# A change to a kernel

A Trainium2 kernel in Tile. Each change is traced through the code before it is run; then its result is given, and at the end why.

## The inputs

From the reference program:

~~~python
D_MODEL = 1024
BATCH = 1
SEQ = 512
DEPTH = 2
GRID_W = 64
HEAD_DIM = D_MODEL // 16
Q_BLOCK = 128
RMS_EPS = 1e-6
NEG_INF = -1e30
NA_HEADS = 4
NA_WIN_H = 8
NA_WIN_W = 16
DIFF_HEADS = 4
DIFF_QK_DIM = HEAD_DIM // 2
DIFF_V_DIM = HEAD_DIM
GQA_Q_HEADS = 4
GQA_KV_HEADS = 2
AXIAL_THETA = 10000.0
DIL_HEADS = 4
DIL_PAIRS = ((128, 1), (512, 4), (2048, 16))
ROPE_THETA = 500000.0
ROPE_FRACTION = 4
D_FF = ((8 * D_MODEL // 3 + 255) // 256) * 256
NA_W = NA_HEADS * HEAD_DIM
DIFF_QK_W = DIFF_HEADS * 2 * DIFF_QK_DIM
DIFF_V_W = DIFF_HEADS * DIFF_V_DIM
GQA_Q_W = GQA_Q_HEADS * HEAD_DIM
GQA_KV_W = GQA_KV_HEADS * HEAD_DIM
DIL_W = DIL_HEADS * HEAD_DIM
IN_SIZES = (NA_W, NA_W, NA_W, DIFF_QK_W, DIFF_QK_W, DIFF_V_W, GQA_Q_W, GQA_KV_W, GQA_KV_W, DIL_W, DIL_W, DIL_W)
IN_WIDTH = sum(IN_SIZES)
MIX_WIDTH = NA_W + DIFF_V_W + GQA_Q_W + DIL_W
kernel_name = 'hybrid_parallel_head_encoder'
~~~

The reference program's inputs, by name, type and shape:

~~~text
x: float32 [1, 512, 1024]
ffn1_norm: float32 [2, 1024]
ffn1_w_gate: float32 [2, 1024, 2816]
ffn1_w_up: float32 [2, 1024, 2816]
ffn1_w_down: float32 [2, 2816, 1024]
mix_norm: float32 [2, 1024]
w_in: float32 [2, 1024, 2816]
w_out: float32 [2, 1024, 1024]
na_q_norm: float32 [2, 64]
na_k_norm: float32 [2, 64]
na_rel_bias: float32 [2, 4, 15, 31]
diff_q_norm: float32 [2, 32]
diff_k_norm: float32 [2, 32]
diff_lambda_q1: float32 [2, 32]
diff_lambda_k1: float32 [2, 32]
diff_lambda_q2: float32 [2, 32]
diff_lambda_k2: float32 [2, 32]
diff_out_norm: float32 [2, 64]
gqa_q_norm: float32 [2, 64]
gqa_k_norm: float32 [2, 64]
dil_q_norm: float32 [2, 64]
dil_k_norm: float32 [2, 64]
ffn2_norm: float32 [2, 1024]
ffn2_w_gate: float32 [2, 1024, 2816]
ffn2_w_up: float32 [2, 1024, 2816]
ffn2_w_down: float32 [2, 2816, 1024]
~~~

## The kernel

This version passes the check below.

~~~python
import math
from contextlib import ExitStack
import numpy as np
import concourse.bass as bass
import concourse.tile as tile
from concourse import mybir
from concourse._compat import with_exitstack
F32 = mybir.dt.float32
F32R = mybir.dt.float32r
AF = mybir.ActivationFunctionType
ALU = mybir.AluOpType
AX = mybir.AxisListType
P = 128
D = 1024
S = 512
DEPTH = 2
F = 2816
NDC = D // P
EPS = 1e-6
BIG = 1e30
GRID_W = 64
RAW = 3
PIECES = 6
AHEAD = 4
NA, DF, GQ, DL = range(4)
ORDER = (NA, DF, DL, GQ)
ENDS = (1.0, 0.9, 0.97, 1.0)
WEIGHTS = (2.6, 4.0, 3.5, 3.5)
C_COLS = {}
_at = 0
for _n, _w in (
    ("ident", 128), ("hd", 2),
    ("dlc", 32), ("dls", 32), ("dfc", 16), ("dfs", 16), ("gqc", 128), ("gqs", 128),
    ("nam", 48), ("na0", 32), ("na3", 32), ("dl", 2048),
):
    C_COLS[_n] = (_at, _w)
    _at += _w
C_WIDTH = _at
C_STAY = C_COLS["dl"][0]
def constants():
    f = np.float32
    c = np.zeros((P, C_WIDTH), f)
    def put(name, a):
        at, w = C_COLS[name]
        c[:, at:at + w] = np.asarray(a, f).reshape(P, w)
    p = np.arange(P)
    put("ident", np.eye(P))
    put("hd", (p[:, None] // 64 == np.arange(2)[None, :]) / 64.0)
    pos = (np.arange(4)[:, None] * 16 + (p // 16) * GRID_W + p % 16).reshape(-1)
    delta = (pos[None, :] - pos[:, None]).reshape(4, P, S).transpose(1, 0, 2)
    n = np.zeros(delta.shape)
    for window, dil in ((128, 1), (512, 4), (2048, 16)):
        side = (window // 2) // dil
        n += (delta % dil == 0) & (np.abs(delta) <= side * dil)
    put("dl", np.where(n > 0, -np.log(np.maximum(n, 1.0)), BIG))
    def rope(pos, dim, theta):
        e = np.arange(0, dim, 2, dtype=f) / f(dim)
        inv = (f(1.0) / np.power(f(theta), e)).astype(f)
        ang = (pos.astype(f)[:, None] * inv[None, :]).astype(f)
        tiles = lambda a: a.astype(f).reshape(4, P, dim // 2).transpose(1, 0, 2)
        return tiles(np.cos(ang)), tiles(np.sin(ang))
    for name, dim in (("dl", 16), ("df", 8)):
        cs, sn = rope(pos, dim, 500000.0)
        put(name + "c", cs)
        put(name + "s", sn)
    rows, cols = rope(pos // GRID_W, 32, 10000.0), rope(pos % GRID_W, 32, 10000.0)
    for i, name in enumerate(("gqc", "gqs")):
        put(name, np.stack([rows[i], cols[i]], axis=1))
    for name, blk, first, width in (("nam", 1, 0, 48), ("na0", 0, 0, 32), ("na3", 3, 32, 32)):
        q = 16 * blk + p % 16
        lo = np.clip(q - 8, 0, 48)
        k = first + np.arange(width)
        inside = (k[None, :] >= lo[:, None]) & (k[None, :] < lo[:, None] + 16)
        put(name, np.where(inside, 0.0, BIG))
    return c
V_COLS = {}
_at = 0
for _n, _w in (
    ("na_q_norm", 64), ("na_k_norm", 64), ("diff_q_norm", 32), ("diff_k_norm", 32),
    ("gqa_q_norm", 64), ("gqa_k_norm", 64), ("dil_q_norm", 64), ("dil_k_norm", 64),
    ("diff_lambda_q1", 32), ("diff_lambda_k1", 32), ("diff_lambda_q2", 32), ("diff_lambda_k2", 32),
):
    V_COLS[_n] = (_at, _w)
    _at += _w
V_WIDTH = _at
class Step:
    def __init__(self, cost, go, src=None, aside=False, ahead=AHEAD):
        self.cost, self.go, self.src, self.aside, self.ahead = cost, go, src, aside, ahead
def weave(mains, fills, ends):
    out, at, prev = [], 0, 0
    placed = []
    for main, fill, end in zip(mains, fills, ends):
        upto = at + end * sum(x.cost for x in main)
        total = sum(x.cost for x in fill)
        done = 0
        for x in fill:
            placed.append((prev + (done + x.cost / 2) / total * (upto - prev), x))
            done += x.cost
        prev = upto
        at += sum(x.cost for x in main)
    at = 0
    for x in (x for main in mains for x in main):
        out.append(x)
        at += x.cost
        while placed and placed[0][0] <= at:
            out.append(placed.pop(0)[1])
    return out + [x for _, x in placed]
@with_exitstack
def encoder(ctx: ExitStack, tc: tile.TileContext, a: dict, out: bass.AP):
    nc = tc.nc
    PS = bass.MemoryType.PSUM
    pool = lambda name, bufs=1, **kw: ctx.enter_context(tc.tile_pool(name=name, bufs=bufs, **kw))
    cp = pool("cp")
    xp = pool("xp")
    wp = pool("wp")
    pp = pool("pp", 6)
    tp = pool("tp")
    ps = pool("ps", 1, space=PS)
    def psum(kind):
        return ps.tile([P, 512], F32, tag="ps" + kind, name="ps" + kind, bufs=2)
    pairs = [0]
    def two_banks():
        pairs[0] += 1
        return [psum(k) for k in ("aa", "bb", "cc", "dd")[(pairs[0] - 1) % 4]]
    cst = cp.tile([P, C_STAY], F32, name="cst")
    ident = cst[:, 0:P]
    gcol = cp.tile([P, 3 * DEPTH + 1, NDC], F32, name="gcol")
    ones = cp.tile([P, P], F32, name="ones")
    def C(name):
        at, w = C_COLS[name]
        return cst[:, at:at + w]
    X = [xp.tile([P, S], F32, name=f"X{c}") for c in range(NDC)]
    XH = [xp.tile([P, S], F32R, name=f"XH{c}") for c in range(NDC)]
    XL = [xp.tile([P, S], F32R, name=f"XL{c}") for c in range(NDC)]
    acc = xp.tile([P, S], F32, name="acc")
    def tmp(name, shape=(P, 512), dt=F32):
        return tp.tile(list(shape), dt, tag="t", name=name, bufs=4)
    def tiny(name, n, bufs=4):
        return tp.tile([P, n], F32, tag="y_" + name, name=name, bufs=bufs)
    def split(src, hi, lo, aside=False):
        nc.scalar.copy(hi, src)
        (nc.gpsimd if aside else nc.vector).tensor_tensor(out=lo, in0=src, in1=hi.bitcast(F32), op=ALU.subtract)
    def run(steps):
        pieces = [x.src + (x.aside,) for x in steps if x.src]
        blocks, left = [], {}
        for b, _, _, _ in pieces:
            if id(b) not in left:
                blocks.append(b)
            left[id(b)] = left.get(id(b), 0) + 1
        raws, ready = {}, []
        loaded, held = [0], [0]
        def place(b, tag="raw"):
            raws[id(b)] = wp.tile([P, b.shape[1], b.shape[2]], F32, tag="raw", name="raw", bufs=RAW) if tag == "raw" else \
                tp.tile([P, 4, 256], F32, tag="pt", name="raw0", bufs=4)
            loaded[0] += 1
            held[0] += tag == "raw"
            return raws[id(b)]
        def load():
            while loaded[0] < len(blocks) and held[0] < RAW:
                b = blocks[loaded[0]]
                nc.sync.dma_start(out=place(b), in_=b)
        firsts = [(b, place(b, ("raw", "pt")[i % 2])) for i, b in enumerate(blocks[:4])]
        for c0, c1 in ((0, 1), (1, 2), (2, 4), (4, 6), (6, 8)):
            for c in range(c0, c1):
                nc.sync.dma_start(out=X[c], in_=a["x"][c * P:(c + 1) * P, :])
            for i in range(2):
                b, raw = firsts[2 * (c0 // 4) + i]
                (nc.scalar if c0 == 0 and i == 0 else nc.sync).dma_start(out=raw[:, c0 % 4:c0 % 4 + c1 - c0, :], in_=b[:, c0 % 4:c0 % 4 + c1 - c0, :])
        load()
        used = 0
        for x in steps:
            used += x.src is not None
            while len(ready) < min(len(pieces), used + x.ahead):
                b, k, n, aside = pieces[len(ready)]
                w = raws[id(b)][:, k:k + n, :]
                hi, lo = (wp.tile([P, 2, b.shape[2]], F32R, tag=z, name=z, bufs=PIECES)[:, :n, :] for z in ("hi", "lo"))
                split(w, hi, lo, aside)
                ready.append((hi, lo))
                left[id(b)] -= 1
                if left[id(b)] == 0:
                    held[0] -= all(b is not blocks[i] for i in (1, 3))
                    load()
            if x.src:
                x.go(ready[used - 1])
            else:
                x.go()
    def rows(w, r0, n, c0, m):
        b = w[r0 * P:(r0 + n) * P, c0:c0 + m].rearrange("(c p) f -> p c f", p=P)
        return [(b, k, 2) for k in range(0, n, 2)]
    def mm3(o, lh, ll, rh, rl, start, stop, shared=False):
        nc.tensor.matmul(o, lh, rh, start=start, stop=False, skip_group_check=shared)
        nc.tensor.matmul(o, lh, rl, start=False, stop=False, skip_group_check=shared)
        nc.tensor.matmul(o, ll, rh, start=False, stop=stop, skip_group_check=shared)
    def feed_high(dc, g):
        nc.scalar.activation(out=XH[dc], in_=X[dc], func=AF.Copy, scale=gcol[:, g, dc:dc + 1])
    def feed_low(dc, g):
        gc = gcol[:, g, dc:dc + 1]
        nc.vector.scalar_tensor_tensor(out=XL[dc], in0=X[dc], scalar=gc, in1=XH[dc].bitcast(F32), op0=ALU.mult, op1=ALU.subtract)
    def square(dc):
        if dc == 0:
            nc.scalar.activation(out=acc, in_=X[dc], func=AF.Square)
        else:
            sq = tmp("sq")
            nc.scalar.activation(out=sq, in_=X[dc], func=AF.Square)
            nc.gpsimd.tensor_tensor(out=acc, in0=acc, in1=sq, op=ALU.add)
    def rsqrt_begin(src, n, scale):
        v, y = (tp.tile([P, n], F32, tag=f"rs{k}", name="rs" + k, bufs=3) for k in "vy")
        nc.vector.tensor_scalar(out=v, in0=src, scalar1=scale, scalar2=EPS, op0=ALU.mult, op1=ALU.add)
        nc.scalar.activation(out=y, in_=v, func=AF.Ln)
        nc.scalar.activation(out=y, in_=y, func=AF.Exp, scale=-0.5)
        return v, y
    def rsqrt_end(v, y, s, r=None, wide=None):
        nc.vector.scalar_tensor_tensor(out=s, in0=y, scalar=-0.5, in1=y, op0=ALU.mult, op1=ALU.mult)
        nc.vector.tensor_tensor(out=s, in0=s, in1=v, op=ALU.mult)
        o = y
        if wide is not None:
            nc.vector.tensor_tensor(out=y, in0=y, in1=r, op=ALU.mult)
            o = wide
            s, y = (z.unsqueeze(2).to_broadcast(wide.shape) for z in (s, y))
        nc.vector.scalar_tensor_tensor(out=o, in0=s, scalar=1.5, in1=y, op0=ALU.add, op1=ALU.mult)
        return o
    def rsqrt(src, n, scale):
        v, y = rsqrt_begin(src, n, scale)
        return rsqrt_end(v, y, tp.tile([P, n], F32, tag="rss", name="rss", bufs=2))
    def token_rstd(bank, preload=True):
        if preload:
            nc.scalar.preload_act_table_set("natural_log_exp_and_others")
        vps = psum(bank)
        for t in range(4):
            nc.tensor.matmul(vps[:, t:t + 1], acc[:, t * P:(t + 1) * P], ones[:, 0:1], start=True, stop=True)
        return rsqrt(vps[:, 0:4], 4, 1.0 / D)
    def ffn(l, names, g_next, last, first=False):
        wg, wu, wd = (a[n][l] for n in names)
        st = {}
        steps = []
        def rstd():
            st["y"] = token_rstd("d", not first)
        def spread():
            dg = tmp("dg", (P, 4, P))
            nc.vector.tensor_tensor(
                out=dg, in0=ident.unsqueeze(1).to_broadcast([P, 4, P]),
                in1=st["y"].unsqueeze(2).to_broadcast([P, 4, P]), op=ALU.mult)
            rps = psum("d")
            nc.tensor.matmul(rps, ones, dg.rearrange("p t q -> p (t q)"), start=True, stop=True)
            st["R"] = tp.tile([P, S], F32, tag="rv", name="R", bufs=1)
            nc.scalar.copy(st["R"], rps)
        def up_products(fp, wi, k0, src):
            def go(w):
                hi, lo = w
                if k0 == 0:
                    if (fp, wi) == (0, 0):
                        pairs[0] = 0
                    st[wi] = two_banks()
                for k in range(src[2]):
                    kc = k0 + k
                    for j in range(2):
                        mm3(st[wi][j], hi[:, k, j * P:(j + 1) * P], lo[:, k, j * P:(j + 1) * P],
                            XH[kc], XL[kc], kc == 0, kc == NDC - 1)
                if k0 + src[2] < NDC:
                    return
                if fp == 0:
                    st["late", wi] = lambda banks=st[wi]: finish_up(fp, wi, banks)
                else:
                    finish_up(fp, wi, st[wi])
            return Step(2600, go, src)
        def finish_up(fp, wi, banks):
            for j in range(2):
                if wi == 0:
                    g = st["g", j] = tmp("g")
                    nc.vector.tensor_tensor(out=g, in0=banks[j], in1=st["R"], op=ALU.mult)
                    nc.scalar.activation(out=g, in_=g, func=AF.Silu)
                else:
                    u = tmp("u")
                    nc.vector.tensor_tensor(out=u, in0=banks[j], in1=st["R"], op=ALU.mult)
                    nc.gpsimd.tensor_tensor(out=u, in0=st["g", j], in1=u, op=ALU.mult)
                    st["u", j] = u
            if wi:
                for j in range(2):
                    h = pp.tile([P, S], F32R, tag="ph", name="ph")
                    lo = pp.tile([P, S], F32R, tag="pl", name="pl")
                    split(st["u", j], h, lo)
                    st["p", fp + j] = h, lo
        def down_products(f0, nf, dp, k0, final, src):
            def go(w):
                hi, lo = w
                if final and not last and dp == k0 == 0 and g_next % 3 == 1:
                    pairs[0] = 1
                if k0 == 0:
                    st["d"] = two_banks()
                end = last and final and dp == NDC - 2 and k0 + 2 == nf
                order = [(k, j) for k in range(2) for j in range(2)]
                for k, j in sorted(order, key=lambda kj: kj[1]) if end else order:
                    kc = k0 + k
                    mm3(st["d"][j], hi[:, k, j * P:(j + 1) * P], lo[:, k, j * P:(j + 1) * P],
                        *st["p", f0 + kc], kc == 0, kc == nf - 1)
                if k0 + 2 == nf:
                    for j in range(2):
                        if last and final:
                            r = slice((dp + j) * P, (dp + j + 1) * P)
                            for q in (slice(0, 256), slice(256, 512)) if dp == NDC - 2 else (slice(0, 512),):
                                o = X[dp + j][:, q]
                                nc.vector.scalar_tensor_tensor(
                                    out=o, in0=st["d"][j][:, q], scalar=0.5, in1=o, op0=ALU.mult, op1=ALU.add)
                                (nc.scalar if j else nc.sync).dma_start(out=out[r, q], in_=o)
                            continue
                        nc.vector.scalar_tensor_tensor(
                            out=X[dp + j], in0=st["d"][j], scalar=0.5, in1=X[dp + j], op0=ALU.mult, op1=ALU.add)
                    if final and not last:
                        for j in range(2):
                            feed_high(dp + j, g_next)
                        for j in range(2):
                            feed_low(dp + j, g_next)
                        for j in range(2 if g_next % 3 == 1 else 0):
                            square(dp + j)
            return Step(2600, go, src)
        groups = ((0, 6), (6, 6), (12, 6), (18, 4))
        for gi, (f0, nf) in enumerate(groups):
            for fp in range(f0, f0 + nf, 2):
                for kb in (0, 4):
                    src = [rows((wg, wu)[wi], kb, 4, fp * P, 256) for wi in range(2)]
                    if first and fp == 0:
                        for k, n in ((0, 1), (1, 1), (2, 2)) if kb == 0 else ((0, 2), (2, 2)):
                            steps += [up_products(fp, wi, kb + k, (src[wi][0][0], k, n)) for wi in range(2)]
                    else:
                        steps += [up_products(fp, wi, kb + 2 * i, src[wi][i]) for wi in range(2) for i in range(2)]
            final = gi == len(groups) - 1
            for dp in range(0, NDC, 2):
                src = rows(wd, f0, 4, dp * P, 256) + (rows(wd, f0 + 4, 2, dp * P, 256) if nf == 6 else [])
                steps += [down_products(f0, nf, dp, k0, final, src[k0 // 2]) for k0 in range(0, nf, 2)]
        late = Step(0, lambda: [st["late", wi]() for wi in range(2)])
        if first:
            for x, n in zip(steps, (1, 2, 1, 2, 2, 3, 3)):
                x.ahead = n
            b = [begin(dc) for dc in range(NDC)]
            return (b[:1] + steps[:1] + b[1:2] + steps[1:2] + b[2:4] + steps[2:4] + b[4:6] + steps[4:6] + b[6:] + steps[6:11]
                    + [Step(0, rstd)] + steps[11:12] + [Step(0, spread), late] + steps[12:])
        begun = [y for dc in range(NDC) for y in (steps[dc], Step(0, lambda dc=dc: square(dc)))]
        return begun + steps[8:9] + [Step(0, rstd)] + steps[9:10] + [Step(0, spread), late] + steps[10:]
    def mix(l):
        w_in, w_out = a["w_in"][l], a["w_out"][l]
        lam_init = 0.8 - 0.6 * math.exp(-0.3 * l)
        my = {}
        rt = lambda t: my["r"][:, t:t + 1]
        OUT = [None] * NDC
        G = [{} for _ in range(4)]
        mask = {}
        def V(name):
            at, w = V_COLS[name]
            return my["vec"][:, at:at + w]
        def fetch():
            my["vec"] = tp.tile([P, V_WIDTH], F32, tag="rv", name="vec", bufs=1)
            nc.gpsimd.dma_start(out=my["vec"], in_=a["vectors"][l].unsqueeze(0).to_broadcast([P, V_WIDTH]))
            for h in range(2):
                fetch_bias(h)
        def prepare():
            for n, sc in (("na", -0.125), ("diff", 32 ** -0.5), ("gqa", 0.125), ("dil", -0.125)):
                nc.vector.tensor_scalar(out=V(n + "_q_norm"), in0=V(n + "_q_norm"), scalar1=sc, scalar2=None, op0=ALU.mult)
            lam2 = tiny("lam2", 64, 1)
            at = V_COLS["diff_lambda_q1"][0]
            l4 = my["vec"][:, at:at + 128].rearrange("p (a b d) -> p a b d", a=2, b=2)
            nc.vector.tensor_tensor(out=lam2.rearrange("p (a d) -> p a d", a=2), in0=l4[:, :, 0, :], in1=l4[:, :, 1, :], op=ALU.mult)
            my["ls"] = tiny("ls", 2, 1)
            nc.vector.reduce_sum(out=my["ls"], in_=lam2.rearrange("p (a d) -> p a d", a=2), axis=AX.X)
            my["ogain"] = tiny("ogain", 1, 1)
            nc.vector.tensor_scalar(out=my["ogain"], in0=gcol[:, 3 * DEPTH, l:l + 1], scalar1=1.0 - lam_init, scalar2=None, op0=ALU.mult)
            for h in range(2):
                build_bias(h, ("na0", "na3"))
                build_bias(h, ("nam",))
        def rstd():
            my["r"] = token_rstd("c")
            le = tiny("le", 2, 1)
            nc.scalar.activation(out=le, in_=my["ls"], func=AF.Exp)
            my["nlam"] = tiny("nlam", 1, 1)
            nc.vector.tensor_tensor(out=my["nlam"], in0=le[:, 1:2], in1=le[:, 0:1], op=ALU.subtract)
            nc.vector.tensor_scalar(out=my["nlam"], in0=my["nlam"], scalar1=-lam_init, scalar2=None, op0=ALU.add)
        BIAS = {"na0": (16, 2), "nam": (0, 3), "na3": (0, 2)}
        def fetch_bias(h):
            mask["raw", h] = tp.tile([P, 8, 48], F32, tag="braw", name="braw", bufs=2)
            nc.gpsimd.dma_start(out=mask["raw", h], in_=a["rel_win"][l, h])
        def build_bias(h, names):
            b = tp.tile([P, 512], F32, tag="msk", name="bias", bufs=6)
            at = 0
            for name in names:
                j0, n = BIAS[name]
                for k in range(n):
                    nc.gpsimd.tensor_tensor(
                        out=b[:, at + k * P:at + (k + 1) * P].rearrange("p (r c) -> p r c", c=16),
                        in0=C(name)[:, 16 * k:16 * (k + 1)].unsqueeze(1).to_broadcast([P, 8, 16]),
                        in1=mask["raw", h][:, :, j0 + 16 * k:j0 + 16 * (k + 1)], op=ALU.subtract)
                for t in {"na0": (0,), "nam": (1, 2), "na3": (3,)}[name]:
                    mask[h, t] = b[:, at:at + n * P]
                at += n * P
        def fetch_masks():
            at = C_COLS["dl"][0]
            for t in range(4):
                mask["dl", t] = tp.tile([P, S], F32, tag="msk", name="dl", bufs=6)
                nc.gpsimd.dma_start(out=mask["dl", t], in_=a["consts"][:, at + t * S:at + (t + 1) * S])
        def project(kind, bank):
            st = G[kind]
            d = 32 if kind == DF else 64
            c0 = (0, 768, 1536, 2048)[kind]
            pre = ("na", "diff", "gqa", "dil")[kind]
            nh = 256 // d
            def products(ch, th, part, src):
                def go(w=None):
                    if th == 0 and part == 0:
                        if ch == (1 if kind == GQ else 2):
                            st["vt"] = tp.tile([P, 4, 256], F32, tag="vt", name="vt", bufs=2)
                        if ch < 2:
                            st["x", ch] = tp.tile([P, 4, 256], F32, tag="qk", name="qk", bufs=2)
                            st["ss", ch] = tp.tile([P, 4, nh], F32, tag=f"ss{nh}", name="ss", bufs=2)
                    if w:
                        st["w"] = w
                    if part == 0:
                        st["ac", th] = psum(bank[ch % len(bank)])
                    acs = [st["ac", th][:, 256 * i:256 * (i + 1)] for i in range(2)]
                    hi, lo = st["w"]
                    for k in range(2):
                        kc = 2 * part + k
                        for i in range(2):
                            t = 2 * th + i
                            xh, xl = (x[kc][:, t * P:(t + 1) * P] for x in (XH, XL))
                            mm3(acs[i], xh, xl, hi[:, k], lo[:, k], kc == 0 and i == 0, kc == NDC - 1 and i == 1, True)
                    if part < 3:
                        return
                    if "r" in my:
                        leave(ch, th, acs)
                    else:
                        my["late"] = my.get("late", []) + [lambda: leave(ch, th, acs)]
                return Step(1300, go, src, bank == "a")
            def leave(ch, th, acs):
                put = lambda t, dst, src: nc.scalar.activation(out=dst, in_=src, func=AF.Copy, scale=rt(t))
                for i in range(2):
                    t, o = 2 * th + i, acs[i]
                    if ch == 2:
                        put(t, st["vt"][:, t, :], o)
                    elif kind == GQ and ch == 1:
                        dup = st["x", 1][:, t, :].rearrange("p (h a d) -> p h a d", h=2, a=2)
                        src = o[:, 0:128].rearrange("p (h d) -> p h d", h=2)
                        put(t, dup, src.unsqueeze(2).to_broadcast([P, 2, 2, 64]))
                        put(t, st["vt"][:, t, 0:128], o[:, 128:256])
                    else:
                        put(t, st["x", ch][:, t, :], o)
                if ch < 2:
                    sq = tmp("sq", (P, 2, nh, d))
                    x2 = st["x", ch][:, 2 * th:2 * th + 2, :].rearrange("p t (h d) -> p t h d", d=d)
                    nc.scalar.activation(out=sq, in_=x2, func=AF.Square)
                    nc.vector.reduce_sum(out=st["ss", ch][:, 2 * th:2 * th + 2, :], in_=sq, axis=AX.X)
            def norm_begin(ch):
                def go():
                    st["rs", ch] = rsqrt_begin(st["ss", ch].rearrange("p t h -> p (t h)"), 4 * nh, 1.0 / d)
                return Step(0, go)
            def norm(ch):
                def go():
                    x = st["x", ch]
                    rs = rsqrt_end(*st["rs", ch], tp.tile([P, 4 * nh], F32, tag="rss", name="rss", bufs=2))
                    x4 = x.rearrange("p t (h d) -> p (t h) d", d=d)
                    nc.vector.tensor_tensor(out=x4, in0=x4, in1=rs.unsqueeze(2).to_broadcast([P, 4 * nh, d]), op=ALU.mult)
                    g = V(pre + ("_q_norm", "_k_norm")[ch])
                    nc.gpsimd.tensor_tensor(out=x4, in0=x4, in1=g.unsqueeze(1).to_broadcast([P, 4 * nh, d]), op=ALU.mult)
                    if kind in (DF, DL):
                        cs, sn = (C(("dl" if kind == DL else "df") + z).rearrange("p (t n) -> p t n", t=4) for z in "cs")
                        turn(x, 0, d // 8, cs, sn)
                    elif kind == GQ:
                        for half in range(2):
                            cs, sn = (C("gq" + z).rearrange("p (h t n) -> p h t n", h=2, t=4)[:, half] for z in "cs")
                            turn(x, 32 * half, 16, cs, sn)
                return Step(1000, go)
            def turn(x, first, n, cs, sn):
                v4 = x.rearrange("p t (h d) -> p t h d", d=d)
                x1, x2 = v4[:, :, :, first:first + n], v4[:, :, :, first + n:first + 2 * n]
                cb, sb = (z.unsqueeze(2).to_broadcast([P, 4, nh, n]) for z in (cs, sn))
                m1, m2 = (tp.tile([P, 4, nh, n], F32, tag="m", name=f"m{i}", bufs=2) for i in range(2))
                op = nc.gpsimd.tensor_tensor
                op(out=m1, in0=x1, in1=sb, op=ALU.mult)
                op(out=m2, in0=x2, in1=sb, op=ALU.mult)
                op(out=x1, in0=x1, in1=cb, op=ALU.mult)
                op(out=x2, in0=x2, in1=cb, op=ALU.mult)
                op(out=x1, in0=x1, in1=m2, op=ALU.subtract)
                op(out=x2, in0=x2, in1=m1, op=ALU.add)
            def transpose(ch, c):
                def go():
                    pt = psum("c")
                    for t in range(4):
                        nc.tensor.transpose(pt[:, t * P:(t + 1) * P], st["x", ch][:, t, c * P:(c + 1) * P], ident)
                    hi = tp.tile([P, S], F32R, tag="qkh", name="qkh", bufs=6)
                    lo = tp.tile([P, S], F32R, tag="qkl", name="qkl", bufs=6)
                    split(pt, hi, lo)
                    st["qk"[ch], c] = hi, lo
                return Step(1300, go)
            steps, late = [], []
            for ch in range(2 if kind == GQ else 3):
                src = rows(w_in, 0, 4, c0 + 256 * ch, 256) + rows(w_in, 4, 4, c0 + 256 * ch, 256)
                some = [products(ch, th, part, src[part] if th == 0 else None) for part in range(4) for th in range(2)]
                steps += some[:2] + late + some[2:]
                late = []
                if ch < 2:
                    steps.append(norm_begin(ch))
                    late = [norm(ch)]
            return steps + late, [transpose(ch, c) for c in range(2) for ch in range(2)]
        evacs = [0]
        def copy_out(kind, dst, src):
            evacs[0] += 1
            if kind == DF or evacs[0] % 2:
                nc.scalar.copy(dst, src)
            else:
                nc.vector.tensor_copy(dst, src)
        def low_rows(sc, n, mask, second):
            pr = tp.tile([P, S], F32, tag=("pr", "p1")[second], name="pr", bufs=(4, 2)[second])
            m = tiny("m", 1)
            if mask is None:
                nc.vector.reduce_max(out=m, in_=sc[:, :n], axis=AX.X, negate=True)
                return pr, m, sc[:, :n], 1.0
            nc.vector.tensor_tensor_reduce(
                out=pr[:, :n], in0=sc[:, :n], in1=mask, scale=1.0, scalar=3.0e38, op0=ALU.add, op1=ALU.min, accum_out=m)
            return pr, m, pr[:, :n], -1.0
        def exp_rows(sm, n, pr, m, src, sign):
            nc.scalar.activation(out=pr[:, :n], in_=src, func=AF.Exp, bias=m, scale=sign, accum_out=sm)
            return pr, sm
        def attend(kind):
            st = G[kind]
            span = lambda t: (max(0, t - 1), min(4, t + 2)) if kind == NA else (0, 4)
            pts, probs = {}, {}
            def score(c, t):
                k0, k1 = span(t)
                n = (k1 - k0) * P
                dd, m = (32, 4) if kind == DF else (64, 2)
                def go():
                    use, my["spare"] = ("bbdd", "c") if kind == DF else ("dd", "b") if t % 2 else ("bb", "d")
                    sc = [psum(k) for k in use]
                    for i, (x, y) in enumerate(((0, 0), (0, 1), (1, 0))):
                        for o, r in zip(sc, range(0, P, dd)):
                            nc.tensor.matmul(o[:, :n], st["q", c][x][r:r + dd, t * P:(t + 1) * P], st["k", c][y][r:r + dd, k0 * P:k1 * P],
                                             start=i == 0, stop=i == 2)
                    mk = lambda i: mask[2 * c + i, t] if kind == NA else mask["dl", t] if kind == DL else None
                    low = [low_rows(sc[i], n, mk(i), kind == DF and i % 2) for i in range(m)]
                    if kind == DF:
                        if t == 0:
                            st["s", c] = tp.tile([P, 8], F32, tag="s8", name="s8", bufs=2)
                        sums = [tiny("sm", 1) if i % 2 else st["s", c][:, 2 * t + i // 2:2 * t + i // 2 + 1] for i in range(m)]
                    else:
                        sums = [tiny("sm", 1) for _ in range(m)]
                    got = [exp_rows(x, n, *y) for x, y in zip(sums, low)]
                    if kind == DF:
                        st["got"] = got
                        return
                    rs = [tiny(f"c{i}", 1, 2) for i in range(2)]
                    for r, (_, sm) in zip(rs, got):
                        nc.vector.reciprocal(out=r, in_=sm)
                    for i, (r, (p, _)) in enumerate(zip(rs, got)):
                        nc.vector.tensor_scalar(out=p[:, :n], in0=p[:, :n], scalar1=r, scalar2=None, op0=ALU.mult)
                        probs[c, t, i] = p
                return Step(WEIGHTS[kind] * n, go)
            def mix_maps(c, t):
                def go():
                    got = st.pop("got")
                    for j in range(2):
                        (p0, s0), (p1, s1) = got[2 * j:2 * j + 2]
                        r, q = (tiny(f"c{i}", 1, 2) for i in range(2))
                        nc.vector.reciprocal(out=r, in_=s1)
                        nc.vector.scalar_tensor_tensor(out=q, in0=s0, scalar=my["nlam"], in1=r, op0=ALU.mult, op1=ALU.mult)
                        nc.vector.scalar_tensor_tensor(out=p0, in0=p1, scalar=q, in1=p0, op0=ALU.mult, op1=ALU.add)
                        probs[c, t, j] = p0
                return Step(0, go)
            def turn(c, t, j):
                k0, k1 = span(t)
                n = (k1 - k0) * P
                def go():
                    for i in ((0, 1) if j is None else (j,)):
                        if t % 2 == 0:
                            pts[c, t // 2, i] = tp.tile([P, 4, 256], F32, tag="pt", name="pt", bufs=4)
                        p = probs.pop((c, t, i))
                        tr = psum("c")
                        for k in range(k1 - k0):
                            nc.tensor.transpose(tr[:, k * P:(k + 1) * P], p[:, k * P:(k + 1) * P], ident)
                        q0 = (t % 2) * P
                        copy_out(kind, pts[c, t // 2, i][:, k0:k1, q0:q0 + P], tr[:, :n].rearrange("p (k q) -> p k q", q=P))
                        if kind == NA and c == 0:
                            h = 2 + i
                            if t == 0:
                                fetch_bias(h)
                                if i == 1:
                                    build_bias(2, ("na0", "na3"))
                                    build_bias(3, ("na0", "na3"))
                            elif t == 2:
                                build_bias(h, ("nam",))
                return Step((1 if j is None else 0.5) * 2 * n, go)
            def values(c, half):
                def go():
                    op = psum(my["spare"])
                    blocks = [(k, 0, 256) for k in range(4)]
                    if kind == NA:
                        blocks = [(0, 0, 256), (1, 0, 256), (2, 128, 256)] if half == 0 else [(3, 0, 256), (2, 0, 256), (1, 0, 128)]
                    for i, (k, q0, q1) in enumerate(blocks):
                        for j in range(2):
                            v0 = c * 64 if kind == GQ else (2 * c + j) * 64
                            nc.tensor.matmul(
                                op[j * 64:(j + 1) * 64, q0:q1],
                                st["vt"][:, k, v0:v0 + 64], pts[c, half, j][:, k, q0:q1],
                                start=i == 0, stop=i == len(blocks) - 1, skip_group_check=kind == NA)
                    part = slice(half * 256, half * 256 + 256)
                    if kind != DF:
                        keep(c, op[:, 0:256], part)
                    else:
                        if half == 0:
                            my["sq"], my["o"] = (tp.tile([P, S], F32, tag="df", name=z, bufs=2) for z in ("dfq", "dfo"))
                        nc.scalar.activation(out=my["sq"][:, part], in_=op[:, 0:256], func=AF.Square)
                        nc.scalar.activation(out=my["o"][:, part], in_=op[:, 0:256], func=AF.Copy, scale=my["ogain"])
                return Step(1900, go)
            def keep(c, o, part=slice(0, S)):
                if part.start == 0:
                    if kind == ORDER[3]:
                        OUT[2 * kind + c] = XH[6 + c], XL[6 + c]
                    else:
                        OUT[2 * kind + c] = tuple(pp.tile([P, S], F32R, tag=n, name="o" + n) for n in ("ph", "pl"))
                hi, lo = OUT[2 * kind + c]
                split(o, hi[:, part], lo[:, part])
            def norm_begin(c):
                def go():
                    ms = psum("c")
                    for t in range(4):
                        nc.tensor.matmul(ms[:, 2 * t:2 * t + 2], my["sq"][:, t * P:(t + 1) * P], C("hd"), start=True, stop=True)
                    r, v = (tp.tile([P, 8], F32, tag=f"n{i}", name=f"n{i}", bufs=2) for i in range(2))
                    nc.vector.reciprocal(out=r, in_=st["s", c])
                    nc.vector.tensor_tensor(out=v, in0=ms[:, 0:8], in1=r, op=ALU.mult)
                    nc.vector.tensor_tensor(out=v, in0=v, in1=r, op=ALU.mult)
                    my["rc"], my["vy"] = r, rsqrt_begin(v, 8, 1.0)
                return Step(300, go)
            def norm_end(c):
                def go():
                    o = my["y"] = tp.tile([P, S], F32, tag="df", name="y", bufs=2)
                    rsqrt_end(*my["vy"], tp.tile([P, 8], F32, tag="rss", name="rss", bufs=2), my["rc"], o.rearrange("p (a d) -> p a d", d=64))
                return Step(0, go)
            def norm(c):
                def go():
                    o = my["y"]
                    tr = psum("c")
                    for t in range(4):
                        nc.tensor.transpose(tr[:, t * P:(t + 1) * P], o[:, t * P:(t + 1) * P], ident)
                    nc.vector.tensor_tensor(out=o, in0=tr, in1=my["o"], op=ALU.mult)
                    keep(c, o)
                return Step(500, go)
            def block(c, t):
                turns = [turn(c, t, j) for j in ((0, 1) if kind == DF else (None,))]
                due = [[values(c, t // 2)]] if t % 2 else []
                if t == 3 and kind == DF:
                    due += [[norm_begin(c), norm_end(c)], [norm(c)]]
                return score(c, t), turns, due, [mix_maps(c, t)] if kind == DF else []
            return [(kind, block(c, t)) for c in range(2) for t in range(4)]
        def attention():
            mains = {kind: [] for kind in ORDER}
            turns, due, out = [], [], None
            for kind, (score, *rest) in [x for kind in ORDER for x in attend(kind)]:
                out = mains[kind]
                out.append(score)
                old, due = due, []
                now = old[0] if old else []
                out += now[:1] + turns
                due = old[1:] + (more if turns else [])
                turns, more, end = rest
                out += end + now[1:]
            out += turns[:1] + [x for y in due for x in y] + turns[1:] + [x for y in more for x in y]
            return [mains[kind] for kind in ORDER]
        def out_product(k0, nk, last=False):
            def products(dp, j, k1, src):
                def go(w=None):
                    if w:
                        my["w", k1] = w
                    if last and dp == k1 == j == 0:
                        pairs[0] = 0
                    if last and k1 == 0 and j == 0:
                        my["d"] = two_banks()
                    elif k1 == 0 and not last:
                        my["d"] = [psum("a")] * 2
                    hi, lo = my["w", k1]
                    for k in range(2):
                        mm3(my["d"][j], hi[:, k, j * P:(j + 1) * P], lo[:, k, j * P:(j + 1) * P], *OUT[k0 + k1 + k],
                            k1 + k == 0, k1 + k == nk - 1)
                    if k1 + 2 < nk:
                        return
                    hold = last and dp == NDC - 2
                    some = (j,) if not hold else (0, 1) if j else ()
                    for i in some:
                        nc.vector.tensor_tensor(out=X[dp + i], in0=my["d"][i], in1=X[dp + i], op=ALU.add)
                    if not last:
                        return
                    for i in some:
                        feed_high(dp + i, 3 * l + 2)
                        my.setdefault("low", []).append(dp + i)
                    while len(my["low"]) > (0 if hold and j else 1):
                        feed_low(my["low"].pop(0), 3 * l + 2)
                return Step(1300, go, src, not last)
            steps = []
            for dp in range(0, NDC, 2):
                src = rows(w_out, k0, nk, dp * P, 256)
                steps += [products(dp, j, 2 * i, None if j else src[i]) for j in range(2) for i in range(nk // 2)]
            return steps
        first, turns = project(ORDER[0], "bda")
        steps = first[:8] + first[9:10] + [Step(0, rstd), Step(0, lambda: [f() for f in my["late"]])] + first[8:9] + first[10:]
        mains = attention()
        mains[0] = turns + mains[0]
        mains[1].insert(len(mains[1]) // 2, Step(0, fetch_masks))
        early = out_product(2 * NA, 4)
        fills = [x + y for x, y in (project(kind, "a") for kind in ORDER[1:3])]
        x, y = project(ORDER[3], "a")
        fills.append(x + early[:8] + y)
        fills.append(early[8:] + out_product(2 * DL, 2))
        steps += weave(mains, fills, ENDS)
        steps += out_product(2 * GQ, 2, True)
        return Step(0, fetch), Step(0, prepare), steps
    ctx.enter_context(tc.manual_schedule())
    nc.scalar.preload_act_table_set("natural_log_exp_and_others")
    nc.scalar.dma_start(out=gcol, in_=a["gains"])
    nc.vector.memset(ones, 1.0)
    def begin(dc):
        def go():
            feed_high(dc, 0)
            feed_low(dc, 0)
            if dc == 5:
                nc.gpsimd.dma_start(out=cst, in_=a["consts"][:, 0:C_STAY])
            for c in {0: (), NDC - 1: (NDC - 2, NDC - 1)}.get(dc, (dc - 1,)):
                square(c)
        return Step(0, go, ahead=0)
    steps = []
    for l in range(DEPTH):
        one = ffn(l, ("ffn1_w_gate", "ffn1_w_up", "ffn1_w_down"), 3 * l + 1, False, l == 0)
        fetch, prepare, mixers = mix(l)
        steps += one[:-8] + [fetch] + one[-8:-6] + [prepare] + one[-6:] + mixers
        steps += ffn(l, ("ffn2_w_gate", "ffn2_w_up", "ffn2_w_down"), 3 * l + 3, l == DEPTH - 1)
    run(steps)
_INS = [
    "x", "ffn1_w_gate", "ffn1_w_up", "ffn1_w_down", "w_in", "w_out", "ffn2_w_gate", "ffn2_w_up", "ffn2_w_down",
]
def kernel(**inputs):
    import concourse.bacc as _bacc
    import concourse.tile as _tile
    from concourse import mybir as _mybir
    from concourse.bass_utils import run_bass_kernel_spmd as _run
    nc = _bacc.Bacc("TRN2", target_bir_lowering=False, num_devices=1, dynamic_dma_scratch_size=4096)
    arr = {n: np.asarray(v) for n, v in inputs.items()}
    given = {n: np.ascontiguousarray(arr[n]) for n in _INS}
    cols = [arr[n][l].reshape(NDC, P).T for l in range(DEPTH) for n in ("ffn1_norm", "mix_norm", "ffn2_norm")]
    cols.append(np.concatenate([np.tile(arr["diff_out_norm"][i % DEPTH], 2).reshape(P, 1) for i in range(NDC)], axis=1))
    given["x"] = np.ascontiguousarray(arr["x"][0].reshape(8, 4, 16, D).transpose(3, 1, 0, 2).reshape(D, S))
    given["gains"] = np.ascontiguousarray(np.stack(cols, axis=1))
    given["vectors"] = np.ascontiguousarray(np.concatenate([arr[n] for n in V_COLS], axis=1))
    rel = np.pad(arr["na_rel_bias"], ((0, 0), (0, 0), (0, 0), (16, 16)))
    given["rel_win"] = np.ascontiguousarray(np.stack(
        [rel[:, :, 7 - r:15 - r, 15 - c:63 - c] for r in range(8) for c in range(16)], axis=2))
    given["consts"] = constants()
    arrays, args = {}, {}
    for name, v in given.items():
        arrays[f"in_{name}_dram"] = v
        args[name] = nc.dram_tensor(f"in_{name}_dram", v.shape, _mybir.dt.from_np(v.dtype), kind="ExternalInput").ap()
    out = nc.dram_tensor("out_0_dram", (D, S), F32, kind="ExternalOutput").ap()
    with _tile.TileContext(nc) as tc:
        encoder(tc, args, out)
    r = _run(nc, [arrays], core_ids=[0])
    o = np.asarray(r.results[0]["out_0_dram"]).reshape(D, 4, 8, 16)
    return np.ascontiguousarray(o.transpose(2, 1, 3, 0).reshape(1, S, D))
~~~

## The check

Each version is built for the chip and then run in the instruction-level simulator with its race detector on. The run must end, and the outputs must be finite and agree with the reference within bounds. A version can fail by a data race, a semaphore race, a deadlock, NaN or inf, wrong values, a read of memory that it has not written, or a refusal by the build. The simulator fills memory that was never written with NaN and refuses most reads of bytes that still belong to an earlier tile. Tile gives a tile its slot at its first write; tiles of one tag take their slots in the order in which the code first writes them, while other ready work may be reordered; a deadlock over slots is found when the kernel is built.

## Change 1, to the kernel above

~~~diff
--- before.py
+++ after.py
@@ -25,7 +25,7 @@
 NA, DF, GQ, DL = range(4)
 ORDER = (NA, DF, DL, GQ)
 ENDS = (1.0, 0.9, 0.97, 1.0)
-WEIGHTS = (2.6, 4.0, 3.5, 3.5)
+WEIGHTS = (2.6, 9.0, 3.5, 3.5)
 C_COLS = {}
 _at = 0
 for _n, _w in (
@@ -480,7 +480,7 @@
                 op(out=x2, in0=x2, in1=m1, op=ALU.add)
             def transpose(ch, c):
                 def go():
-                    pt = psum("c")
+                    pt = psum("c" if kind == ORDER[0] else "a")
                     for t in range(4):
                         nc.tensor.transpose(pt[:, t * P:(t + 1) * P], st["x", ch][:, t, c * P:(c + 1) * P], ident)
                     hi = tp.tile([P, S], F32R, tag="qkh", name="qkh", bufs=6)
@@ -606,7 +606,7 @@
                             my["sq"], my["o"] = (tp.tile([P, S], F32, tag="df", name=z, bufs=2) for z in ("dfq", "dfo"))
                         nc.scalar.activation(out=my["sq"][:, part], in_=op[:, 0:256], func=AF.Square)
                         nc.scalar.activation(out=my["o"][:, part], in_=op[:, 0:256], func=AF.Copy, scale=my["ogain"])
-                return Step(1900, go)
+                return Step(700 if kind == DF else 1900, go)
             def keep(c, o, part=slice(0, S)):
                 if part.start == 0:
                     if kind == ORDER[3]:
@@ -649,16 +649,16 @@
             return [(kind, block(c, t)) for c in range(2) for t in range(4)]
         def attention():
             mains = {kind: [] for kind in ORDER}
-            turns, due, out = [], [], None
-            for kind, (score, *rest) in [x for kind in ORDER for x in attend(kind)]:
+            turns, more, due, out = [], [], [], None
+            for kind, (score, own, after, end) in [x for kind in ORDER for x in attend(kind)]:
                 out = mains[kind]
                 out.append(score)
-                old, due = due, []
-                now = old[0] if old else []
-                out += now[:1] + turns
-                due = old[1:] + (more if turns else [])
-                turns, more, end = rest
-                out += end + now[1:]
+                out += (due.pop(0) if due else []) + turns
+                due += more
+                turns, more = own, after
+                if kind == DF:
+                    out += end + turns + [x for y in after[:1] for x in y]
+                    turns, more = [], after[1:]
             out += turns[:1] + [x for y in due for x in y] + turns[1:] + [x for y in more for x in y]
             return [mains[kind] for kind in ORDER]
         def out_product(k0, nk, last=False):
~~~

### Trace

1. The diff by hunk.
 - `WEIGHTS` for DF goes from 4.0 to 9.0, which is only a `Step` cost used in `weave`.
 - `transpose` takes its PSUM tile from tag "psc" for NA and from "psa" for DF, DL and GQ.
 - `values` costs 700 for DF, again a cost only.
 - `attention()` gets a new ordering. It touches the emission order of `score`, `mix_maps`, `turn`, `values`, `norm_begin`, `norm_end` and `norm`, and through them the tags "pt", "pr", "p1", "df" and "psc", and the shared names `my["sq"]`, `my["o"]`, `my["y"]`, `my["spare"]`.

2. Costs. `weave` appends every item of `mains` in list order and inserts fills at positions computed from cost. A changed cost moves projection steps among attention steps but never swaps two main steps. Could a DF fill land after its consumer? For DF's main (index 1), the fill is DL's projection, placed up to `end` = 0.9 of that main's cost, so it ends before DL's scores begin. Zero-cost steps stay in place. Closed.

3. `transpose` on "psa". Each tag has `bufs=2`, and a [128, 512] F32 tile is 2 KiB per partition, one bank. Eight banks over four tags are unchanged. In the fills, `products` with bank "a" opens a tile per `th` (two live per `ch`). A `y` transpose comes after all of `x`, once both accumulators have been evacuated by `leave`. For GQ the order is `x + early[:8] + y`. `early` comes from `out_product(2 * NA, 4)`, which has four steps per `dp`, so eight steps finish two whole groups and both "psa" tiles have been read by the X adds. No transpose falls inside an open accumulation on "psa". `pt` is written by PE and read by `split` on ScalarE and VectorE, with no GpSimd because `aside` defaults to False, so the operands are legal. Closed.

4. `attention()` on the NA blocks. Block 0: `score(0,0)`, then `turns=[turn(0,0)]`. Block 1: `score(0,1)`, `turn(0,0)`, `more=[[values(0,0)]]`. Block 2: `score(0,2)`, `turn(0,1)`, `due=[[values(0,0)]]`. Block 3: `score(0,3)`, `values(0,0)`, `turn(0,2)`. Values always follow both turns of their half. Block 7: `score(1,3)`, `values(1,0)`, `turn(1,2)`, with `more=[[values(1,1)]]`.

5. The NA to DF seam. Block 8: `score` DF(0,0), the NA `turn(1,3)`, `due=[[NA values(1,1)]]`, then `mix_maps(0,0)` and both DF turns. Block 9: `score(0,1)`, NA `values(1,1)`, `mix_maps`, two turns, `values(0,0)`. Do the four "pt" slots suffice? DF's first pair takes the slots of NA (1, half 0), whose `values(1,0)` came in block 7. DF's second pair, at block 10, takes those of NA (1, half 1), read in block 9. That holds.

6. DF probabilities. "pr" has 4 slots with two tiles per score, and "p1" has 2 slots with two per score. `mix_maps` now follows its score within the same block and the turns follow that, so both pairs are released before the next score writes. `st.pop("got")` finds its own score's entry. Closed.

7. DF blocks 10 to 12. Block 10: `score(0,2)`, `mix_maps`, turns. Block 11 (t=3): `after` is `[[values(0,1)], [norm_begin(0), norm_end(0)], [norm(0)]]`. The code `out += end + turns + [x for y in after[:1] for x in y]` emits `values(0,1)` at once, and `more = after[1:]`. Block 12: `score(1,0)`, with `due` empty at the pop, so nothing is popped. Then `due += more` gives `[[norm_begin(0), norm_end(0)], [norm(0)]]`.

8. Block 13, c=1, t=1. `score(1,1)`, then `due.pop(0)` emits `norm_begin(0)` and `norm_end(0)`, leaving `due=[[norm(0)]]`. `after[:1]` is `[values(1,0)]`, so `mix_maps(1,1)`, both turns and `values(1,0)` follow in the same block. Only block 14 emits `score(1,2)` and then `norm(0)`. The emitted order is therefore `norm_end(0)`, `values(1,0)`, `norm(0)`.

9. Question: does `values(1,0)` disturb what `norm(0)` needs? With `half == 0` it runs `my["sq"], my["o"] = (tp.tile([P, S], F32, tag="df", name=z, bufs=2) ...)`, rebinding `my["o"]` to c=1's tile, called o1 here. `norm(0)` evaluates `in1=my["o"]` when it is emitted, after this, so it names o1, with y0 from `my["y"]`.

   In the earlier ordering, block 14 emitted `norm_begin(0)` and `norm_end(0)`, block 15 emitted `norm(0)`, and only block 16 emitted `values(1,0)`, so the rebinding came later.

10. Slots of "df", with two buffers. First writes in code order: sq0, o0, y0, sq1, o1. After `norm_begin(0)` has read sq0, y0 gets a slot. o0 has no reader left, since `norm(0)` names o1, so its last access is the ScalarE write of `values(0,1)` and its slot is free. y0 holds one slot and sq1 takes the other. The first write of o1, `nc.scalar.activation(out=my["o"][:, part], ...)` in `values(1,0)`, needs a slot held by y0 or sq1.

11. When are those released? y0's last accesses are in `norm(0)`: four transposes read it, then `tensor_tensor(out=o, in0=tr, in1=my["o"])` rewrites y0 while reading o1, then `keep` reads it. That instruction depends on o1's write, which awaits y0's release. sq1's last reader is `norm_begin(1)`, after c=1's second half, and it needs the ScalarE write of sq1 in `values(1,1)`, which `tc.manual_schedule()` keeps behind o1's first write, so sq1 cannot be released first either. The cycle is closed whatever the timing, because the first writes of a tag keep code order and `tc.manual_schedule()` keeps ScalarE's instructions in the written order.

12. If the slot cycle did not exist, `norm(0)` would read o1 columns 256 to 511 before `values(1,1)` wrote them, and the wrong map for the rest. That fault lies behind the cycle, since o1's first write is never placed.

13. Weighing: costs, the "psa" transposes, "pt", "pr" and the NA seam hold. The "df" tag needs y0, sq1 and o1 alive together in two slots, with y0's release depending on o1. This is certain and independent of timing, so the forecast is a deadlock over slots, met while the kernel is built and ahead of the unwritten read.

Verdict before the run: it deadlocks (chance of passing: 3 in 100).

### Result

The version deadlocked.

~~~text
DeadlockException: Deadlock detected!
Tile raw_5126 (needed by I-5127, InstDMACopy from kernel.py::161) is waiting for a slot of tag 'raw' (without tag= or offset=, a tile's tag is its name) of pool 'wp' (bufs=3); all of that tag's slots are held by raw_4584, raw_4767, raw_4909.
Tile dfo_4935 (needed by I-4937, InstActivation from kernel.py::608) is waiting for a slot of tag 'df' of pool 'tp' (bufs=2); all of that tag's slots are held by dfq_4934, y_4877.
Tile psa_4995 (needed by I-4996, InstMatmult from kernel.py::485) is waiting for a slot of tag 'psa' (without tag= or offset=, a tile's tag is its name) of pool 'ps' (bufs=2); all of that tag's slots are held by psa_4719, psa_4986.
If the tiles on a line above must be live at the same time, raise bufs= for their tag or give some of them another tag.
  line 756, in kernel: with _tile.TileContext(nc) as tc:
~~~

## Trying a fix

Steps 8 to 11 found this: `dfo_4935`, first written by I-4937 at line 608, is c=1's `my["o"]`, and `dfq_4934` and `y_4877` hold both `df` slots. The `raw` and `psa` waits likely queue behind that ScalarE write. A repair must emit `norm(0)` before `values(1,0)`.

~~~diff
--- before.py
+++ after.py
@@ -659,5 +659,5 @@
                 if kind == DF:
                     out += end + turns + [x for y in after[:1] for x in y]
-                    turns, more = [], after[1:]
+                    turns, more, due = [], [], due + after[1:]
             out += turns[:1] + [x for y in due for x in y] + turns[1:] + [x for y in more for x in y]
             return [mains[kind] for kind in ORDER]
~~~

Block 12 now pops `norm_begin(0)` and `norm_end(0)`, block 13 `norm(0)` ahead of `values(1,0)`, so y0 reads o0 and both slots are free for sq1 and o1. For c=1 the pair falls in block 16 and `norm(1)` in 17, before DL's first values. NA's `values(1,1)` still pops in block 9. The remaining risk is a second wait on "psa" or "qkh" hidden by the first, which the counts do not suggest. Chance of passing: 88 in 100.

The patched version passed the check.

The run confirms that with `norm(0)` ahead of `values(1,0)` the build completes and the outputs agree with the reference; the patched version was not run on a chip. It shows no second wait on "psa" or "qkh". The patch cures the fault: `norm(0)` reads its own `my["o"]` again. The words "must emit" in the try are too strong: a separate name for each `c`, together with enough "df" slots, would also remove the cycle by the code, though that was not run. In the try's "y0 reads o0", it is `norm(0)` that reads o0 and multiplies it into y0. All of the change stays, with DF's norms one block sooner. No run tested the new costs or the "psa" transposes alone.

## Why change 1 failed

The check text gives the rule: a tag's tiles take their slots at their first writes, in code order. A tile whose last reader depends on a later tile of the tag can keep that later tile from its slot for good, when the other slots are held as well.

Before the change the loop split `due` with `old[1:]` and emitted `norm(0)` in block 15, ahead of `values(1,0)` in block 16, so the old binding of `my["o"]` was consumed before it was replaced.

On a chip. The build stops while the instructions are being ordered, so no program exists and nothing reaches a chip.

The trace in hindsight. Steps 8 to 11 decided it, and they hold: the emitted order and the closed cycle over the two "df" slots.

The 'psa' line does not refute step 3, since that wait is likely a consequence of the stalled ScalarE write, and the patched version passes with the "psa" transposes in place. The second fault in step 12, `norm(0)` reading c=1's `my["o"]`, was not run. The patched version lacks it, because there `norm(0)` is emitted before the rebinding.

To carry over. When a change reorders emitted steps that share the slots of a tag, list that tag's first writes and last reads in the new order. When they share a rebound name such as `my["o"]`, check that the consumer of the old binding is still emitted before the rebinding, or keeps its own reference to the old tile.
